# A change to a kernel

A Trainium2 kernel in raw Bass. Each change is traced through the code before it is run; then its result is given, and at the end why.

## The inputs

From the reference program:

~~~python
D_MODEL = 2048
BATCH = 1
SEQ = 256
DEPTH = 1
MEM_LEN = 256
CHUNK = 64
EPS = 1e-6
GLA_HEADS = 4
GLA_DK = D_MODEL // 16
GLA_DV = D_MODEL // 8
GLA_QK = GLA_HEADS * GLA_DK
GLA_V = GLA_HEADS * GLA_DV
GLA_RANK = 16
GLA_TAU = 16.0
GDN_HEADS = 8
GDN_DK = D_MODEL // 16
GDN_DV = D_MODEL // 16
GDN_QK = GDN_HEADS * GDN_DK
GDN_V = GDN_HEADS * GDN_DV
CONV_W = 4
XA_HEADS = 4
XA_DH = D_MODEL // 8
XA_W = XA_HEADS * XA_DH
N_BRANCH = 3
D_FF = ((8 * D_MODEL // 3 + 255) // 256) * 256
IN_SIZES = (GLA_QK, GLA_QK, GLA_V, GLA_RANK, GLA_V,
            2 * GDN_QK + GDN_V, GDN_HEADS, GDN_HEADS, GDN_V,
            XA_W, N_BRANCH * D_MODEL)
W_IN_COLS = sum(IN_SIZES)
kernel_name = "hybrid_gla_gdn_memxattn_macaron"
_drawn_inputs = setup_inputs
def setup_inputs(seed: int = 0) -> dict:
    key = jax.random.key(seed)
    ks = iter(list(jax.random.split(key, 40)))
    L = DEPTH
    def dense(shape, fan_in):
        return jax.random.normal(next(ks), shape, jnp.float32) * (fan_in ** -0.5)
    def gain(n):
        return 1.0 + 0.02 * jax.random.normal(next(ks), (L, n), jnp.float32)
    x = jax.random.normal(next(ks), (BATCH, SEQ, D_MODEL), jnp.float32)
    mem = jax.random.normal(next(ks), (BATCH, MEM_LEN, D_MODEL), jnp.float32)
    dt = jnp.exp(jax.random.uniform(next(ks), (L, GDN_HEADS), jnp.float32,
                                    jnp.log(1e-3), jnp.log(1e-1)))
    gdn_dt_bias = dt + jnp.log(-jnp.expm1(-dt))
    gdn_a_log = jnp.log(jax.random.uniform(next(ks), (L, GDN_HEADS), jnp.float32, 1.0, 16.0))
    return {
        "x": x,
        "mem": mem,
        "n_ffn1_pre": gain(D_MODEL),
        "w_ffn1_gu": dense((L, D_MODEL, 2 * D_FF), D_MODEL),
        "w_ffn1_down": dense((L, D_FF, D_MODEL), D_FF),
        "n_ffn1_post": gain(D_MODEL),
        "n_mix_pre": gain(D_MODEL),
        "w_in": dense((L, D_MODEL, W_IN_COLS), D_MODEL),
        "gla_w_lr2": dense((L, GLA_RANK, GLA_QK), GLA_RANK),
        "gla_b_lr": 0.1 * jax.random.normal(next(ks), (L, GLA_QK), jnp.float32),
        "gla_norm": gain(GLA_DV),
        "gdn_conv": dense((L, CONV_W, 2 * GDN_QK + GDN_V), CONV_W),
        "gdn_a_log": gdn_a_log,
        "gdn_dt_bias": gdn_dt_bias,
        "gdn_norm": gain(GDN_DV),
        "mem_norm": gain(D_MODEL),
        "w_mem_kv": dense((L, D_MODEL, 2 * XA_W), D_MODEL),
        "w_up_gla": dense((L, GLA_V, D_MODEL), GLA_V),
        "w_up_gdn": dense((L, GDN_V, D_MODEL), GDN_V),
        "w_up_xa": dense((L, XA_W, D_MODEL), XA_W),
        "w_out": dense((L, D_MODEL, D_MODEL), D_MODEL),
        "n_mix_post": gain(D_MODEL),
        "n_ffn2_pre": gain(D_MODEL),
        "w_ffn2_gu": dense((L, D_MODEL, 2 * D_FF), D_MODEL),
        "w_ffn2_down": dense((L, D_FF, D_MODEL), D_FF),
        "n_ffn2_post": gain(D_MODEL),
    }
def setup_inputs(seed=0):
    import zlib
    import numpy as np
    out = dict(_drawn_inputs(seed))
    spreads = {}
    factors = {'n_ffn1_pre': 2.868,
     'n_ffn1_post': 4.085,
     'gla_norm': 132.684,
     'gdn_norm': 132.445,
     'mem_norm': 29.717,
     'n_mix_post': 3.944,
     'n_ffn2_pre': 18.825,
     'n_ffn2_post': 93.76,
     'gla_b_lr': 2.807}
    for name, (base, spread) in spreads.items():
        noise = np.random.default_rng([zlib.crc32(name.encode()), seed]).standard_normal(out[name].shape)
        drawn = base * np.exp(spread * noise) if base else spread * noise
        out[name] = __import__('jax').numpy.asarray(drawn.astype(out[name].dtype))
    for name, factor in factors.items():
        out[name] = (out[name] * factor).astype(out[name].dtype)
    return out
~~~

## The kernel

This version passes the check below. Parts that the changes do not touch are left out, as marked.

~~~python
import math
import concourse.bass as bass
from concourse import mybir
from contextlib import ExitStack
D = 2048
SEQ = 256
P = 128
NT = SEQ // P
D_FF = ((8 * D // 3 + 255) // 256) * 256
CW = 512
UK = 2
RING = 4
# ... lines 13 to 18 left out
GLA_QK, GLA_V, RANK = GLA_H * GLA_DK, GLA_H * GLA_DV, 16
# ... lines 20 to 36 left out
KT_D = D // P
# ... lines 38 to 47 left out
UB, QB = {}, {}
# ... lines 49 to 61 left out
T_X, T_U, T_M3, T_H2 = 0, 4, 8, 9
# ... lines 63 to 71 left out
def hybrid_layer(nc, a, out, h_dram, mk_dram, mv_dram):
# ... lines 73 to 79 left out
    with ExitStack() as ctx:
        def sb(name, shape, dt=fp32):
            return ctx.enter_context(nc.sbuf_tensor(name, shape, dt))
        def overlay(*groups):
# ... lines 84 to 95 left out
            sb("held_" + groups[0][0][0], [P, most // 4])
            return made
        sems = {}
        def sem(name):
            if name not in sems:
                sems[name] = ctx.enter_context(nc.semaphore(name))
            return sems[name]
        def once(name):
            for of, names in ONCE.items():
                if name in names:
                    return sem(of), names.index(name) + 1
        raw = sb("raw", [P, RING, UK, CW])
        whi = sb("whi", [P, RING, UK, CW], f32r)
        wlo = sb("wlo", [P, RING, UK, CW], f32r)
        ov = overlay(
            [("act_hi", [P, KT_F, SEQ], f32r), ("act_lo", [P, KT_F, SEQ], f32r)],
            [("u_hi", [P, KT_D, SEQ], f32r), ("u_lo", [P, KT_D, SEQ], f32r),
# ... lines 113 to 126 stand in the diff
        ov = overlay(
            [("x_hi", [P, KT_D, SEQ], f32r), ("x_lo", [P, KT_D, SEQ], f32r)],
            [("below_mt", [P, 12, SEQ], fp32), ("m_turned", [P, NT * CW], fp32), ("below_ms", [P, 12, SEQ], fp32),
             ("m_swapped", [P, NT * CW], fp32)],
            [("sq", [P, 8, P], fp32), ("decT", U4, fp32), ("dec", U4, fp32), ("zb", U4, fp32),
             ("kbn", [P, 2, P], fp32), ("kend", [P, 2, P], fp32), ("qe", [P, 2, P], fp32),
# ... lines 133 to 139 left out
        zbh, zbl, sqh, sql = (ov[k] for k in ("zbh", "zbl", "sqh", "sql"))
        x_hi, x_lo = ov["x_hi"], ov["x_lo"]
        m_turned, m_swapped = ov["m_turned"][:, :], ov["m_swapped"][:, :]
        block_res, block_post = (None, res_mix, ov["res_ffn2"]), (None, post_mix, ov["post_ffn2"])
        sq, decT, dec, zb, kbn, kend, qe = (ov[k] for k in ("sq", "decT", "dec", "zb", "kbn", "kend", "qe"))
        zg, gqk, cb, xqT, ge, gq = (ov[k] for k in ("zg", "gqk", "cb", "xqT", "ge", "gq"))
        att, rg, mkh, mvh = (ov[k] for k in ("att", "rg", "mkh", "mvh"))
# ... lines 147 to 149 left out
        ov = overlay(
# ... lines 151 to 153 left out
        nat, res, pr, yr, gates = (ov[k] for k in ("nat", "res", "pr", "yr", "gates"))
# ... lines 155 to 175 left out
        masks = sb("masks", [P, 8, P])
        ident = masks[:, 0, :]
        onesr = sb("onesr", [P, P], f32r)
        ones = onesr[:, :].bitcast(fp32)
        ghr = sb("ghr", [P, NT, GDN_H], f32r)
        tri = sb("tri", [P, P])
        lowA = sb("lowA", [P, P])
        highB = sb("highB", [P, P])
        lev = masks[:, 1:8, :]
        blk = sb("blk", [P, 6, P], mybir.dt.bfloat16)
        vecT = sb("vecT", [P, 4 * KT_D + 4])
        convT = sb("convT", [P, TAPS, 3, GDN_H])
        gnorm = sb("gnorm", [P, GLA_DV])
        dnorm = sb("dnorm", [P, GDN_D])
        small = sb("small", [P, NT, 32])
        alog = sb("alog", [P, GDN_H])
        dtb = sb("dtb", [P, GDN_H])
        st = sb("st", [P, 7, NT, GDN_H])
        stw = sb("stw", [P, 4, NT, GDN_H])
        gs = sb("gs", [P, 14, 2])
# ... lines 196 to 201 stand in the diff
        rsw = sb("rsw", [P, 7, NT])
        rs = sb("rs", [P, 7, NT])
        bias_c = sb("bias_c", [P, 1])
        mx = sb("mx", [P, 4, NT])
        oss = sb("oss", [P, 4])
        gss = sb("gss", [P, NT])
        lr2g = sb("lr2g", [RANK, P])
        ov = overlay([("junk", [P, CW], mybir.dt.bfloat16)], [("lrT", [RANK, SEQ], fp32)])
        junk, lrT = ov["junk"], ov["lrT"]
        acc = ctx.enter_context(nc.psum_tensor("acc", [P, 2, NT, CW], fp32))
        mix = ctx.enter_context(nc.psum_tensor("mix", [P, 4, CW], fp32))
# ... lines 213 to 223 left out
        x_v, mem_v, out_v = tok(a["x"][0]), tok(a["mem"][0]), tok(out[0])
        h_v = tok(h_dram)
        mk_v = mk_dram.rearrange("(k p) m -> p k m", p=P)
        mv_v = tok(mv_dram)
        hi_ready, lo_ready, unit_used = sem("hi_ready"), sem("lo_ready"), sem("unit_used")
        raw_full = [sem(f"raw_full{s}") for s in range(RING)]
        acc_out = [sem("acc_out0"), sem("acc_out1")]
        t_done, t_hi, t_lo = sem("t_done"), sem("t_hi"), sem("t_lo")
        def half_tiles(count):
            return 2 * count
# ... lines 234 to 237 left out
        def swap_quarters(dst, src, done):
            for j in range(4):
                for q in range(4):
                    nc.gpsimd.dma_start(dst[32 * j:32 * j + 32, q * 256:(q + 1) * 256],
                                        src[32 * q:32 * q + 32, j * 256:(j + 1) * 256]).then_inc(done, 16)
# ... lines 243 to 257 left out
        def _(sp):
            def load(n, j, pieces):
# ... lines 260 to 263 left out
                for src in pieces:
# ... lines 265 to 267 left out
                    sp.dma_start(raw[:, s, :, col:col + w], src).then_inc(raw_full[s], inc)
# ... lines 269 to 299 left out
            sp.dma_start(vec[0:KT_D, :], a["n_ffn1_pre"].rearrange("o (k p) -> (o k) p", p=P)).then_inc(sem("gain_in"), 16)
# ... lines 301 to 329 left out
        def _(pl):
# ... lines 331 to 345 left out
            for k, name in enumerate(("n_mix_pre", "mem_norm", "n_ffn2_pre"), 1):
                pl.dma_start(vec[k * KT_D:(k + 1) * KT_D, :], rows(a[name])).then_inc(sem("vecs_in"), 16)
            pl.dma_start(vec[4 * KT_D:4 * KT_D + 4, :], rows(a["gla_b_lr"])).then_inc(sem("vecs_in"), 16)
# ... lines 349 to 374 left out
            for dst, src in ((gnorm[:, :], a["gla_norm"].broadcast_to([P, GLA_DV])),
# ... lines 376 to 378 left out
                pl.dma_start(dst, src).then_inc(sem("small_in"), 16)
            def rsqrt(k, half=False, t=None):
# ... lines 381 to 384 left out
                pl.tensor_scalar(rsw[:, k, ts], ssum[:, k, ts], f / D, f * EPS, ALU.mult, ALU.add).then_inc(sem("norm_mean"), 1)
# ... lines 386 to 390 left out
            def fetch(c):
                if c == 0:
                    pl.wait_ge(unit_used, UB["mem"])
# ... lines 394 to 401 left out
            def swap_rows(r, dst, src, before):
# ... lines 403 to 405 left out
                swap_quarters(dst, src, rows_swapped(r)[0])
            rsqrt(R_X)
            pl.engine_nop().then_inc(sem("act_lo"), 1)
            for c in range(4):
# ... lines 410 to 413 left out
                if c >= 2:
                    swap_rows(R_MEMORY + c - 2, swapped, turned, c - 2)
                    pl.wait_ge(sem("squared"), 8 * R_MEM + 2 * (c - 1))
# ... lines 417 to 426 left out
                    fetch(c + 2)
            rsqrt(R_H1)
            pl.wait_ge(unit_used, UB["mem"])
            w_all = a["w_in"][0].rearrange("(k p) n -> p k n", p=P)
            pl.dma_start(wsm[:, :, 0:RANK], w_all[:, :, IN_LR:IN_LR + RANK]).then_inc(sem("wsm_in"), 16)
# ... lines 432 to 441 stand in the diff
                pl.wait_ge(sem("out_turned"), g + 2)
                if g:
                    pl.wait_ge(sem("out_lo"), g)
                swap_quarters(o_swapped, o_turned, sem("out_swapped"))
            for g in range(NG):
                groups_done(pl, g)
                pl.dma_start(mkh[:, :, :], mk_v[:, ds(g * 2, 2), :]).then_inc(sem("mkv_in"), 16)
# ... lines 449 to 452 left out
                for dst, o in ((zbh, 10), (zbl, 12)):
                    ins = pl.tensor_tensor(dst[:, :, :].rearrange("p (h t) n -> p h t n", t=NT),
# ... lines 455 to 466 left out
                for l in range(1, 7):
                    dst, src = lleft[l - 1].rearrange("p (u b m) -> p u b m", u=4, m=1 << l), halves(lmat, l, 0)
                    if l == 1:
                        one = ones[:, 0:P // 2].rearrange("p (b m) -> p b m", m=1 << l).unsqueeze(1)
                        pl.tensor_tensor(dst, src, one.broadcast_to([P, 4, P // 4, 2]), ALU.mult).then_inc(sem("lleft_ready"), 1)
                    else:
                        pl.tensor_copy(dst, src).then_inc(sem("lleft_ready"), 1)
# ... lines 474 to 491 left out
        def _(pe):
            def unit(n, j, hi, lo, k0, par, first, last, before):
                s = j % RING
                pe.wait_ge(lo_ready, n + 1)
                if first and (not isinstance(before, int) or before > 0):
                    pe.wait_ge(acc_out[par], before)
# ... lines 498 to 510 left out
            def front(f, q):
                n0, tq = UB[f"gu{f + 1}"], (T_X, T_H2)[f]
                if f == 1:
                    pe.wait_ge(acc_out[0], q)
                for t in range(NT):
                    for j in range(SKEW):
# ... lines 517 to 519 left out
                        else:
                            pe.wait_ge(t_lo, half_tiles(tq) + j + 1)
# ... lines 522 to 547 left out
            def transposed(tq, src, pair, free=0):
                if not isinstance(tq, int) or tq - free > 0:
                    pe.wait_ge(t_lo, half_tiles(tq - free))
# ... lines 551 to 555 left out
            def gu(f, i, first):
                base, q = UB[f"gu{f + 1}"], QB[f"gu{f + 1}"] // 2
                def between(j):
                    if first and j < U_D - 1:
                        pe.wait_ge(t_lo, half_tiles((T_X, T_H2)[f]) + j + 2)
                    if first and f == 0 and j == U_D:
                        pe.wait_ge(sem("vecs_in"), 5 * 16)
                        nc.tensor.transpose(mix[:, 3, 0:4 * KT_D + 4], vec[:, :], ident[0:4 * KT_D + 4, 0:4 * KT_D + 4])
                        nc.tensor.transpose(mix[:, 3, P:P + TAPS * 24], convn[:, :],
                                            ident[0:TAPS * 24, 0:TAPS * 24]).then_inc(sem("vecT_done"), 1)
                if first:
                    front(f, q)
                    pe.wait_ge(t_lo, half_tiles((T_X, T_H2)[f]) + SKEW + 1)
# ... lines 569 to 580 left out
            def second_rows(f, c):
# ... lines 582 to 586 left out
                for blk in range(4):
                    ins = nc.tensor.transpose(v[:, blk, P:2 * P], nat[:, 1, c * CW + blk * P:c * CW + (blk + 1) * P], ident)
# ... lines 589 to 595 left out
            def down(f):
                base, q = UB[f"down{f + 1}"], QB[f"down{f + 1}"] // 2
# ... lines 598 to 607 left out
                            back(at(base, i, 2 * U_F, half * U_F), half * U_F, U_F, act_hi, act_lo, half)
            def memory():
                base, q = UB["mem"], QB["mem"] // 2
                def between(j):
                    j += 2 * U_D * i
                    if j in (3, 5, 7, 9):
# ... lines 614 to 629 stand in the diff
                        chunk(at(base, i, 2 * U_D, half * U_D), half * U_D, U_D, x_hi, x_lo, half, q + i, between)
            def small_steps(j):
# ... lines 632 to 645 stand in the diff
                    for t in range(NT):
                        ins = nc.tensor.transpose(mix[0:RANK, 1, t * P:(t + 1) * P], small[:, t, 0:RANK], ident)
                    ins.then_inc(once("lrT_done")[0], 1)
                if j == 7:
                    pe.wait_ge(*once("logdecay"))
                    av = st[:, 0].rearrange("p t h -> p (t h)")
                    nc.tensor.matmul(mix[:, 2, 0:16], tri[:, :], av, start=True, stop=True)
                    nc.tensor.matmul(mix[:, 2, 16:32], ones[:, :], av, start=True, stop=True).then_inc(once("gsum_done")[0], 1)
            def mixer_steps(slot, g):
# ... lines 655 to 657 left out
                qp = QB["proj"] // 2
                need = lambda name, n=None: pe.wait_ge(sem(name), g + 1 if n is None else n)
                if j == 0:
                    groups_done(pe, g)
                    pe.wait_ge(acc_out[0], qp + g * 2 + 1)
                    pe.wait_ge(acc_out[1], qp + g * 2 + 1)
                    for b in range(3):
                        for h in range(2):
                            for t in range(NT):
                                o = (b % 2) * 256 + h * P
                                ins = nc.tensor.transpose(mix[:, b, h * SEQ + t * P:h * SEQ + (t + 1) * P],
                                                          pr[:, b // 2, t, o:o + P], ident)
# ... lines 670 to 675 left out
                if j == 2:
                    need("qexp_ready")
                    need("dexp_ready")
                    pe.wait_ge(acc_out[1], qp + g * 2 + 2)
# ... lines 680 to 746 left out
                if j == 9:
                    need("xa_lo", g + 2)
                    pe.wait_ge(acc_out[0], qp + g * 2 + 2)
# ... lines 750 to 768 left out
                if j == 20:
                    need("pairs_ready")
                    nc.tensor.transpose(m4(3)[:, 1, :], pairs[:, 0, :], ident).then_inc(sem("pairs_turned"), 1)
# ... lines 772 to 822 left out
            def output():
                def between(j):
# ... lines 825 to 827 left out
                    if j == 5:
                        pe.wait_ge(t_lo, half_tiles(T_M3 + 1))
# ... lines 830 to 836 left out
            nc.tensor.transpose(mix[:, 3, 0:KT_D], vec[0:KT_D, :], ident[0:KT_D, 0:KT_D]).then_inc(sem("vecT_done"), 1)
# ... lines 838 to 847 left out
            pe.wait_ge(t_lo, half_tiles(T_U + 4))
# ... lines 849 to 862 left out
        def _(ac):
            act = nc.scalar.activation
            def split(n, per_i, j):
# ... lines 866 to 870 left out
                act(whi[:, s], raw[:, s], ACT.Copy).then_inc(hi_ready, 1)
# ... lines 872 to 876 left out
            def squares(k, c, src):
                for t in range(NT):
                    n = 8 * k + 2 * c + t
                    if n:
                        ac.wait_ge(sem("squared"), n)
                    act(junk[:, :], src[:, t, :], ACT.Square, accum_out=ssp[:, k, t, c:c + 1]).then_inc(sem("squared"), 1)
            def square_rows(n, b, t):
# ... lines 884 to 888 left out
                ac.wait_ge(sem("squared"), 8 * k + 6 + t)
                act(junk[:, :], acc[:, 1, t, :], ACT.Square, accum_out=ssp[:, k, t, 3:4]).then_inc(sem("squared"), 1)
            def square_product(n, par, b, c):
                k = (None, R_OUT, R_D2)[b]
                ac.wait_ge(unit_used, n + 1)
                for t in range(NT):
                    ac.wait_ge(sem("squared"), 8 * k + 2 * c + t)
                    if t == 1:
                        ac.wait_ge(sem("taken"), 8 * (b - 1) + 2 * c + 1)
                    act(junk[:, :], acc[:, par, t, :], ACT.Square, accum_out=ssp[:, k, t, c:c + 1]).then_inc(sem("squared"), 1)
# ... lines 899 to 909 left out
            def upper(tq, dst, pair, gain=None, scale=1.0):
                v = mix[:, 2 * pair:2 * pair + 2, :].rearrange("p b (k s) -> p (b k) s", s=SEQ)
                ac.wait_ge(t_done, tq + 1)
                if gain is None:
                    act(dst, v, ACT.Copy, scale=scale).then_inc(t_hi, 2)
# ... lines 915 to 921 left out
            def upper_act(n, dst):
                ac.wait_ge(sem("act_swapped"), 256 * n + 256)
                act(blocks(dst), swapped.rearrange("p (q b l) -> p b q l", q=4, l=32), ACT.Copy).then_inc(sem("act_hi"), 1)
# ... lines 925 to 928 left out
            def take_out(n, par, dst, k):
# ... lines 930 to 932 left out
                ins.then_inc(acc_out[par], 1)
            def gu(f, i, first):
                n0, q = UB[f"gu{f + 1}"], QB[f"gu{f + 1}"] // 2
                def tasks(j):
# ... lines 937 to 941 left out
                    if first and f == 0 and j == U_D:
                        ac.wait_ge(sem("vecT_done"), 2)
                        act(vecT[:, KT_D:], mix[:, 3, KT_D:4 * KT_D + 4], ACT.Copy).then_inc(sem("vecT_ready"), 1)
                        act(convT[:, :, :, :].rearrange("p a b c -> p (a b c)"), mix[:, 3, P:P + TAPS * 24],
                            ACT.Copy).then_inc(sem("vecT_ready"), 1)
# ... lines 947 to 949 left out
                    if j == U_D - 1:
                        if first:
                            ac.wait_ge(sem("norm_rs"), norm_at((R_X, R_H2)[f]))
                            ac.wait_ge(t_lo, half_tiles((T_X, T_H2)[f] + 4))
# ... lines 954 to 956 left out
                        if not first:
                            ac.wait_ge(acc_out[1], q + i)
                        for t in range(NT):
                            ins = act(nat[:, t, 0:CW], acc[:, 0, t, :], ACT.Silu, scale=rs[:, (R_X, R_H2)[f], t:t + 1])
                        ins.then_inc(acc_out[0], 1)
# ... lines 962 to 964 left out
            def down(f):
                n0, q = UB[f"down{f + 1}"], QB[f"down{f + 1}"] // 2
                def tasks(j):
# ... lines 968 to 973 left out
                    if f == 0 and j + 2 * U_F * i - MEM_TIME in MEM_AT:
                        c = MEM_AT.index(j + 2 * U_F * i - MEM_TIME)
                        ac.wait_ge(*rows_swapped(R_MEMORY + c))
                        upper_turned(x_hi[:, 4 * c:4 * c + 4, :], swapped, 2 * KT_D + 4 * c, sem("rows_hi"))
                    if f == 0 and i == 1 and j in (5, 8):
                        ac.wait_ge(acc_out[j // 8], q + 1)
                        squares(R_D1, j // 8, nat[:, :, j // 8 * CW:(j // 8 + 1) * CW])
                    if j % U_F == U_F - 1:
                        par = j // U_F
                        c = 2 * i + par
                        if f == 0 and i == 1:
                            ac.wait_ge(acc_out[par], q + i + 1)
# ... lines 986 to 993 left out
            def memory():
                def tasks(j):
                    if j in (3, 5, 7, 9):
                        c = (j - 3) // 2
                        ac.wait_ge(unit_used, UB["mem"])
                        upper(T_U + c, u_hi[:, 4 * c:4 * c + 4, :], c % 2, KT_D + 4 * c)
                    if j in (4, 6, 8, 10):
                        c = (j - 4) // 2
                        squares(R_H1, c, nat[:, :, c * CW:(c + 1) * CW])
# ... lines 1003 to 1023 stand in the diff
                ins.then_inc(sem("st_act"), 1)
                stc[0] += 1
                ac.wait_ge(sem("st_act"), stc[0])
# ... lines 1027 to 1033 stand in the diff
                    for t in range(NT):
                        ins = act(small[:, t, :], mix[:, 1, t * 32:(t + 1) * 32], ACT.Copy, scale=rs[:, R_H1, t:t + 1])
                    ins.then_inc(once("small_out")[0], 1)
                    ac.wait_ge(*once("small_out"))
                    act(stw[:, 0], small[:, :, RANK:RANK + GDN_H], ACT.Tanh, scale=0.5).then_inc(once("tanh_b")[0], 1)
                if j == 3:
                    ac.wait_ge(*once("lrT_done"))
                    act(lrT[:, :], mix[0:RANK, 1, 0:SEQ], ACT.Copy).then_inc(once("lrT_ready")[0], 1)
# ... lines 1042 to 1051 left out
            def mixer_steps(slot, g):
# ... lines 1053 to 1056 left out
                qp = QB["proj"] // 2
                if j == 0:
# ... lines 1059 to 1061 left out
                    for b in range(3):
                        for h in range(2):
                            ins = act(conv[:, 2 * b + h, :], mix[:, b, h * SEQ:(h + 1) * SEQ], ACT.Copy,
# ... lines 1065 to 1069 left out
                if j == 2:
# ... lines 1071 to 1074 left out
                    act(xqT[:, :, :], m2(3), ACT.Copy).then_inc(sem("xq_ready"), 1)
                    need("conv_done", g * 3 + 1)
                    act(conv[:, 0:2, :], conv[:, 0:2, :], ACT.Silu).then_inc(sem("conv_silu"), 1)
                if j == 3:
# ... lines 1079 to 1085 left out
                    act(sqh[:, :, :], sq[:, :, :], ACT.Copy).then_inc(sem("sq_hi"), 1)
# ... lines 1087 to 1099 left out
                if j == 6:
# ... lines 1101 to 1106 left out
                    act(probT[:, :, :], m2(3), ACT.Copy).then_inc(sem("probT_ready"), 1)
                if j == 7:
                    need("xa_o")
                    act(o_hi[:, 2, ds(g * 2, 2), :], m2(3), ACT.Copy).then_inc(sem("xa_hi"), 1)
                if j == 9:
                    need("gla_in")
                    act(gqk[:, 0, :], m2(3)[:, 0, :], ACT.Copy, scale=GLA_DK ** -0.5)
                    act(gqk[:, 1, :], m2(3)[:, 1, :], ACT.Copy).then_inc(sem("gqk_ready"), 1)
# ... lines 1115 to 1121 left out
                for l in range(1, 7):
                    if j == 6 + 2 * l:
                        need("ux_done", g * 7 + l + 1)
                        act(tinv, m4(2)[:, 0:2, :], ACT.Copy).then_inc(sem("tinv_ready"), 1)
# ... lines 1126 to 1132 left out
                if j == 19:
                    need("gla_s", g * 4 + 4)
                    act(bias_c[:, :], cb[:, 0, P - 1:P], ACT.Copy, scale=1.0 / GLA_TAU).then_inc(sem("bias_c"), 1)
# ... lines 1136 to 1138 left out
                if j == 20:
                    need("gdn_uw")
                    act(wTn, m4(2)[:, 0:2, :], ACT.Copy).then_inc(sem("wT_ready"), 1)
                if j == 21:
                    need("gla_x")
                    act(attx, mix[:, 3, 0:P], ACT.Copy).then_inc(sem("attx_ready"), 1)
                    need("gdn_s")
                    act(state, m4(1)[:, 0:2, :], ACT.Copy).then_inc(sem("state_ready"), 1)
# ... lines 1147 to 1172 left out
            def group(g, mixed, last=None):
                def tasks(j):
# ... lines 1175 to 1180 left out
                    if j in TAKE_AT:
                        c = TAKE_AT.index(j)
                        if mixed is None and c == 0:
                            ac.wait_ge(sem("h_stored"), 4 * 16)
                            ac.wait_ge(t_lo, half_tiles(T_U + 4))
# ... lines 1186 to 1209 left out
            def up(p):
                def tasks(j):
                    if j % U_O == 0:
                        k = j // U_O
                        if k == 0:
                            ac.wait_ge(acc_out[1], QB[f"gates{p}"] // 2 + 3)
# ... lines 1216 to 1239 left out
            act(vecT[:, 0:KT_D], mix[:, 3, 0:KT_D], ACT.Copy).then_inc(sem("vecT_ready"), 1)
            ac.wait_ge(sem("vecT_ready"), 1)
            for s in range(RING):
# ... lines 1243 to 1245 left out
                act(whi[:, s], raw[:, s], ACT.Copy).then_inc(hi_ready, 1)
# ... lines 1247 to 1269 left out
        def _(ve):
            tt, stt, ts = nc.vector.tensor_tensor, nc.vector.scalar_tensor_tensor, nc.vector.tensor_scalar
            def split(n, j):
                s = j % RING
                ve.wait_ge(hi_ready, n + LOOK + 1)
                tt(wlo[:, s], raw[:, s], whi[:, s].bitcast(fp32), ALU.subtract).then_inc(lo_ready, 1)
# ... lines 1276 to 1280 left out
            def lower(tq, dst, dst_hi, pair, gain=None, scale=None):
                v = mix[:, 2 * pair:2 * pair + 2, :].rearrange("p b (k s) -> p (b k) s", s=SEQ)
                hi = dst_hi.bitcast(fp32)
                if gain is not None:
                    for half in range(2):
                        ve.wait_ge(t_hi, half_tiles(tq) + half + 1)
# ... lines 1287 to 1289 left out
                        ins.then_inc(t_lo, 1)
                    return
                ve.wait_ge(t_hi, half_tiles(tq + 1))
# ... lines 1293 to 1296 left out
                ins.then_inc(t_lo, 2)
# ... lines 1298 to 1300 left out
            def lower_rows(f, c, t):
                v = mix[:, 2 * c:2 * c + 2, :].rearrange("p b (k s) -> p (b k) s", s=SEQ)
                rows, gain = slice(t * P, (t + 1) * P), (0, 3 * KT_D)[f] + 4 * c
                for half in range(2):
                    if t == 0:
                        ve.wait_ge(sem("first_hi"), 4 * f + 2 * c + half + 1)
                    else:
                        ve.wait_ge(t_hi, half_tiles((T_X, T_H2)[f] + c) + half + 1)
# ... lines 1309 to 1311 left out
                    ins.then_inc(sem("first_lo") if t == 0 else t_lo, 1)
            def norm_sum(k, t=None):
                ts = slice(0, NT) if t is None else slice(t, t + 1)
                ve.wait_ge(sem("squared"), 8 * k + 8 - (t == 0))
                nc.vector.tensor_reduce(ssum[:, k, ts], ssp[:, k, ts], AXX, ALU.add).then_inc(sem("norm_sum"), 1)
# ... lines 1317 to 1321 left out
                    ve.wait_ge(sem("taken"), 8 * b - 1 + t)
                ins = stt(nat[:, t, cs], nat[:, t, cs], rs[:, k, t:t + 1], block_res[b][:, t, cs], ALU.mult, ALU.add)
                ins.then_inc(sem("h_first" if t == 0 else "h_ready"), 1)
            def residual(b, k, c):
# ... lines 1326 to 1333 left out
                tt(nat[:, :, cs], nat[:, :, cs], res[:, c % 2], ALU.add).then_inc(sem("h_ready"), 1)
            def gu(f, i, first):
                n0, q = UB[f"gu{f + 1}"], QB[f"gu{f + 1}"] // 2
                k = (R_X, R_H2)[f]
                def tasks(j):
# ... lines 1339 to 1349 left out
                    if j == 2 * U_D - 1:
# ... lines 1351 to 1353 left out
                        ve.wait_ge(acc_out[0], q + i + 1)
                        for t in range(NT):
                            ins = stt(nat[:, t, CW:2 * CW], acc[:, 1, t, :], rs[:, k, t:t + 1], nat[:, t, 0:CW], ALU.mult, ALU.mult)
                        ins.then_inc(acc_out[1], 1)
                slots(n0, i, 2 * U_D, tasks)
            def take_rows(n, b, t):
                k, cs = (None, R_OUT, R_D2)[b], slice(3 * CW, 4 * CW)
                if t == 0:
# ... lines 1362 to 1370 stand in the diff
                ve.wait_ge(acc_out[1], ready)
                if f == 1:
                    ve.wait_ge(sem("h_stored"), 8 * 16)
                for t in range(NT):
                    ins = nc.vector.transpose(turned.rearrange("p (j k t l) -> p t k j l", j=4, t=NT, l=32)[:, t],
                                              nat[:, t, CW:2 * CW].rearrange("p (k j l) -> p k j l", j=4, l=32))
                ins.then_inc(sem("act_turned"), 1)
            def lower_act(n, dst, hi):
                ve.wait_ge(sem("act_hi"), n + 1)
                v = lambda t: t.rearrange("p k (t q l) -> p (k t) q l", t=NT, l=32)
                tt(v(dst), swapped.rearrange("p (q b l) -> p b q l", q=4, l=32), v(hi).bitcast(fp32),
                   ALU.subtract).then_inc(sem("act_lo"), 1)
            def turn_rows(dst, src, done):
                for t in range(NT):
                    ins = nc.vector.transpose(dst.rearrange("p (j k t l) -> p t k j l", j=4, t=NT, l=32)[:, t],
                                              src[:, t, :].rearrange("p (k j l) -> p k j l", j=4, l=32))
                ins.then_inc(done, 1)
            def lower_turned(dst, hi, src, gain, done):
                for k in range(4):
                    for t in range(NT):
                        scale = 0.5 if gain is None else vecT[:, gain + k:gain + k + 1]
                        ins = stt(by_token(dst)[:, k, t], by_block(src)[:, k, t], scale, by_token(hi)[:, k, t].bitcast(fp32),
                                  ALU.mult, ALU.subtract)
                ins.then_inc(done, 1)
            def take_product(n, par, b, c):
                ve.wait_ge(unit_used, n + 1)
                cs = slice(c * CW, (c + 1) * CW)
                if b == 0:
                    nc.vector.tensor_copy(nat[:, :, cs], acc[:, par]).then_inc(acc_out[par], 1)
# ... lines 1400 to 1402 left out
                tt(nat[:, 1, cs], acc[:, par, 1, :], block_post[b][:, cs], ALU.mult).then_inc(sem("taken"), 1)
                ve.wait_ge(sem("squared"), 8 * (None, R_OUT, R_D2)[b] + 2 * c + 1)
                tt(nat[:, 0, cs], acc[:, par, 0, :], block_post[b][:, cs], ALU.mult).then_inc(sem("taken"), 1)
                ve.wait_ge(sem("taken"), 8 * (b - 1) + 2 * c + 2)
                ve.wait_ge(sem("squared"), 8 * (None, R_OUT, R_D2)[b] + 2 * c + 2)
                nc.vector.engine_nop().then_inc(acc_out[par], 1)
            def down(f):
                n0, q = UB[f"down{f + 1}"], QB[f"down{f + 1}"] // 2
                def tasks(j):
# ... lines 1412 to 1421 left out
                    if f == 0 and j + 2 * U_F * i - MEM_TIME in MEM_AT:
# ... lines 1423 to 1425 left out
                        lower_turned(x_lo[:, rows, :], x_hi[:, rows, :], swapped, 2 * KT_D + 4 * c, sem("rows_lo"))
# ... lines 1427 to 1432 left out
            def memory():
                def tasks(j):
                    if j == 0:
                        norm_sum(R_D1)
                    if j in (1, 3, 5, 7):
                        residual(0, R_D1, (j - 1) // 2)
                    if j in (3, 5, 7, 9):
                        c = (j - 3) // 2
                        rows = slice(4 * c, 4 * c + 4)
# ... lines 1442 to 1450 stand in the diff
                    ve.wait_ge(*once("tanh_b"))
                    ts(st[:, 2], stw[:, 0], 0.5, 0.5, ALU.mult, ALU.add).then_inc(once("beta")[0], 1)
                    tt(stw[:, 1], small[:, :, RANK + GDN_H:32], dtb[:, :].unsqueeze(1).broadcast_to([P, NT, GDN_H]),
                       ALU.add).then_inc(once("a_bias")[0], 1)
                if j == 4:
                    ve.wait_ge(*once("softplus"))
                    stt(stw[:, 2], stw[:, 1], 0.0, stw[:, 2], ALU.max, ALU.add).then_inc(once("softplus_sum")[0], 1)
# ... lines 1458 to 1464 left out
                    tt(st[:, 6], st[:, 0], ghr[:, :, :].bitcast(fp32), ALU.subtract).then_inc(once("g_lo")[0], 1)
                    ve.wait_ge(*once("g_lo"))
                if j == 8:
# ... lines 1468 to 1471 left out
                    tt(stw[:, 0], mix[:, 2, 16:32].rearrange("p (t h) -> p t h", t=NT), st[:, 1], ALU.subtract).then_inc(once("g_rest")[0], 1)
# ... lines 1473 to 1475 left out
            def mixer_steps(slot, g):
# ... lines 1477 to 1490 left out
                if j == 0:
# ... lines 1492 to 1494 left out
                    nc.vector.tensor_copy(blr[:, :], vecT[:, ds(g + 4 * KT_D, 1)]).then_inc(sem("group_consts"), 1)
# ... lines 1496 to 1508 left out
                if j == SPLIT_SUMS:
                    need("sq_hi")
                    tt(sql[:, :, :], sq[:, :, :], sqh[:, :, :].bitcast(fp32), ALU.subtract).then_inc(sem("sq_split"), 1)
# ... lines 1512 to 1532 left out
                if j == 6:
# ... lines 1534 to 1539 left out
                    tt(attnT, m4(0), decT[:, :, :], ALU.mult).then_inc(sem("l_ready"), 1)
                    need("qexp_ready")
                    tt(qe[:, :, :], conv[:, 0:2, P:2 * P], qe[:, :, :], ALU.mult).then_inc(sem("qe_ready"), 1)
# ... lines 1543 to 1553 left out
                for l in range(7):
                    if l == 0 and j == 7:
                        need("ux_done", g * 7 + 1)
                        tt(zb[:, :, :], m4(0), lev[:, 0, :].unsqueeze(1).broadcast_to([P, 4, P]), ALU.mult).then_inc(sem("z_ready"), 1)
                        need("z_ready", g * 7 + 1)
                        tt(xinv, ident.unsqueeze(1).broadcast_to([P, 4, P]), zb[:, :, :], ALU.subtract).then_inc(sem("x_ready"), 1)
# ... lines 1560 to 1564 left out
                    if l and j == 7 + 2 * l:
                        need("xz_done", g * 6 + l)
                        upper = halves(xinv, l, 1)
                        tt(upper, upper, m4(1)[:, 0:2, :].rearrange("p h (t b m) -> p (h t) b m", t=NT, m=1 << l),
                           ALU.subtract).then_inc(sem("x_ready"), 1)
                        if l < 6:
                            left(l + 1)
                if j == 8:
                    need("xa_hi")
                    tt(o_lo[:, 2, ds(g * 2, 2), :], m2(3), o_hi[:, 2, ds(g * 2, 2), :].bitcast(fp32), ALU.subtract).then_inc(sem("xa_lo"), 1)
                if j == 10:
                    need("lsl", g * 2 + 1)
                    ts(lsn, mix[:, 3, 0:SEQ], blr[:, 0:1], 0.0, ALU.add, ALU.min).then_inc(sem("lsn_ready"), 1)
# ... lines 1578 to 1585 left out
                for n in range(4):
# ... lines 1587 to 1594 left out
                    if j == 13 + 2 * n:
# ... lines 1596 to 1600 left out
                        if n == 3:
                            need("att_ready", g * 4 + 4)
                            tt(pairs[:, 0, :], pairs[:, 0, :], pairs[:, 1, :], ALU.add).then_inc(sem("pairs_ready"), 1)
# ... lines 1604 to 1614 left out
                if j == 20:
# ... lines 1616 to 1618 left out
                    tt(att1, m4(3)[:, 1, :], tri[:, :], ALU.mult).then_inc(sem("att_upper"), 1)
                    need("att_upper")
                    tt(att[:, 1], att[:, 1], own, ALU.add).then_inc(sem("att_sum"), 1)
                    need("gxe_ready")
                    tt(gq[:, 0, 0:P], gqk[:, 0, P:2 * P], ge[:, 0, 0:P], ALU.mult)
                    tt(gq[:, 0, P:2 * P], gqk[:, 1, 0:P], ge[:, 0, P:2 * P], ALU.mult).then_inc(sem("gx_ready"), 1)
# ... lines 1625 to 1631 left out
                if j == 23:
                    need("gsq_ready")
                    nc.vector.tensor_reduce(gss[:, :], gq[:, :, :], AXX, ALU.add).then_inc(sem("gss_ready"), 1)
                    need("osq_ready")
                    nc.vector.tensor_reduce(oss[:, :], osq[:, :, :], AXX, ALU.add).then_inc(sem("oss_ready"), 1)
# ... lines 1637 to 1690 left out
            def up(p):
                def tasks(j):
                    if j % U_O == U_O - 1:
# ... lines 1694 to 1697 left out
                        if br == 0:
                            if n:
                                ve.wait_ge(sem("rows_turned"), R_MIXED + n)
                            stt(msum[:, :, :], gates[:, k], 1.0, acc[:, k % 2], ALU.add, ALU.mult).then_inc(acc_out[k % 2], 1)
                        else:
                            stt(mtmp[:, :, :], gates[:, k], 1.0, acc[:, k % 2], ALU.add, ALU.mult).then_inc(acc_out[k % 2], 1)
                            ve.wait_ge(acc_out[k % 2], QB[f"up{p}"] // 2 + k // 2 + 1)
# ... lines 1705 to 1793 left out
~~~

## The check

Each version is built for the chip and then run in the instruction-level simulator with its race detector on. The run must end, and the outputs must be finite and agree with the reference within bounds. A version can fail by a data race, a semaphore race, a deadlock, NaN or inf, wrong values, a read of memory that it has not written, or a refusal by the build. The simulator fills memory that was never written with NaN and refuses most reads of bytes that still belong to an earlier tile. The race detector takes semaphore waits and drains, with what follows from them, as order. Queue order serves between TensorE's matmuls and transposes, except in the row-tile case below; on another engine it does not order a compute instruction's write after an earlier compute instruction's read, whatever the distance. It also counts as data races, when nothing orders them, two engines on one PSUM bank and 32-partition quadrant, reads included; two matmuls from different row tiles of one tiling mode into one bank and quadrant; and two Pool instructions in which different Q7 cores both read or both write the same 16 partitions, the cores being counted from each operand's start partition. A wait on an engine's compute instruction covers its earlier compute instructions. Most reads of SBUF or PSUM bytes last written under another tensor's name are refused, padding included.

## Change 1, to the kernel above

~~~diff
--- before.py
+++ after.py
@@ -113,14 +113,15 @@
              ("o_hi", [P, 3, KT_O, SEQ], f32r), ("o_lo", [P, 3, KT_O, SEQ], f32r),
              ("msum", [P, NT, CW], fp32), ("mtmp", [P, NT, CW], fp32)],
             [("below", [P, 2 * KT_D, SEQ], fp32), ("mkn", [P, NT, CW], fp32), ("mvn", [P, NT, CW], fp32),
-             ("mkT", [P, 4, SEQ], fp32), ("wsm", [P, KT_D, 32], fp32), ("wsmh", [P, KT_D, 32], f32r),
-             ("wsml", [P, KT_D, 32], f32r), ("small_T", [32, SEQ], fp32)],
+             ("mkT", [P, 4, SEQ], fp32), ("wsm", [P, KT_D, 32], fp32), ("wsm2", [P, KT_D, 64], f32r),
+             ("small_T", [64, SEQ], fp32)],
             [("below_post", [P, 80, SEQ], fp32), ("post_a", [P, 2, CW], fp32)],
             [("res_mix", [P, NT, D], fp32), ("post_mix", [P, D], fp32)],
             [("vec", [4 * KT_D + 4, P], fp32), ("convn", [TAPS * 24, P], fp32)])
         act_hi, act_lo, u_hi, u_lo = ov["act_hi"], ov["act_lo"], ov["u_hi"], ov["u_lo"]
         o_hi, o_lo, msum, mtmp = ov["o_hi"], ov["o_lo"], ov["msum"], ov["mtmp"]
-        mkn, mvn, mkT, wsm, wsmh, wsml = (ov[k] for k in ("mkn", "mvn", "mkT", "wsm", "wsmh", "wsml"))
+        mkn, mvn, mkT, wsm, wsm2 = (ov[k] for k in ("mkn", "mvn", "mkT", "wsm", "wsm2"))
+        wsmh, wsml = wsm2[:, :, 0:32], wsm2[:, :, 32:64]
         small_T, vec, convn, post_a = ov["small_T"], ov["vec"], ov["convn"], ov["post_a"]
         res_mix, post_mix = ov["res_mix"], ov["post_mix"]
         U4 = [P, 4, P]
@@ -196,6 +197,7 @@
         cwg = sb("cwg", [P, TAPS * 3, 2])
         blr = sb("blr", [P, 1])
         cst = sb("cst", [P, 2])
+        fold = sb("fold", [64, 32])
         halfn = sb("halfn", [P, NT])
         ssp = sb("ssp", [P, 7, NT, 4])
         ssum = sb("ssum", [P, 7, NT])
@@ -432,10 +434,14 @@
             pl.dma_start(wsm[:, :, RANK:32], w_all[:, :, IN_B:IN_B + 2 * GDN_H]).then_inc(sem("wsm_in"), 16)
             for i in range(2):
                 pl.wait_ge(sem("mk_ready"), i + 1)
-                pl.dma_start(mk_v[:, 4 * i:4 * i + 4, :], mkT[:, :, :]).then_inc(sem("mk_stored"), 16)
+                src = mkT[:, :, :].rearrange("p k (j t l) -> p (k j) t l", t=NT, l=32)
+                for q in range(4):
+                    for t in range(NT):
+                        dst = mk_dram[i * CW:(i + 1) * CW, t * P + q * 32:t * P + (q + 1) * 32].rearrange("(b r) m -> r b m", r=32)
+                        pl.dma_start(dst, src[32 * q:32 * q + 32, :, t, :]).then_inc(sem("mk_stored"), 16)
                 pl.wait_ge(acc_out[1], QB["mem"] // 2 + i + 1)
                 pl.dma_start(mv_v[:, :, i * CW:(i + 1) * CW], mvn[:, :, :]).then_inc(sem("mv_stored"), 16)
-            pl.wait_ge(sem("mk_stored"), 2 * 16)
+            pl.wait_ge(sem("mk_stored"), 16 * 16)
             pl.wait_ge(sem("mv_stored"), 2 * 16)
             pl.wait_ge(unit_used, UB["proj"])
             def swap_out(g):
@@ -614,16 +620,6 @@
                         c = (j - 3) // 2
                         pe.wait_ge(sem("h_ready"), c + 1)
                         transposed(T_U + c, nat[:, :, c * CW:(c + 1) * CW], c % 2, min(c, 1))
-                    if j in (12, 25):
-                        pe.wait_ge(acc_out[0], q + j // 16 + 1)
-                        pe.wait_ge(t_lo, half_tiles(T_U + 4))
-                        if j == 25:
-                            pe.wait_ge(sem("mk_ready"), 1)
-                        v = mix[:, 2:4, :].rearrange("p b (k s) -> p (b k) s", s=SEQ)
-                        for blk in range(4):
-                            for t in range(NT):
-                                ins = nc.tensor.transpose(v[:, blk, t * P:(t + 1) * P], mkn[:, t, blk * P:(blk + 1) * P], ident)
-                        ins.then_inc(sem("mk_done"), 1)
                 pe.wait_ge(sem("rows_lo"), R_MEMORY + 4)
                 for i in range(2):
                     for half in range(2):
@@ -632,14 +628,15 @@
                 if j == 0:
                     pe.wait_ge(*once("wsm_lo"))
                     for k in range(KT_D):
-                        for m, (x, w) in enumerate(((u_hi, wsmh), (u_hi, wsml), (u_lo, wsmh))):
-                            ins = nc.tensor.matmul(mix[0:32, 0, 0:SEQ], w[:, k, :], x[:, k, :],
-                                                   start=k == 0 and m == 0, stop=k == KT_D - 1 and m == 2)
+                        for m, x in enumerate((u_hi, u_lo)):
+                            ins = nc.tensor.matmul(mix[0:64, 0, 0:SEQ], wsm2[:, k, :], x[:, k, :],
+                                                   start=k == 0 and m == 0, stop=k == KT_D - 1 and m == 1)
                     ins.then_inc(once("small_done")[0], 1)
                 if j == 1:
                     pe.wait_ge(*once("small_T_ready"))
                     for t in range(NT):
-                        ins = nc.tensor.transpose(mix[:, 1, t * 32:(t + 1) * 32], small_T[:, t * P:(t + 1) * P], ident[0:32, 0:32])
+                        ins = nc.tensor.matmul(mix[:, 1, t * 32:(t + 1) * 32], small_T[:, t * P:(t + 1) * P], fold[:, :],
+                                               start=True, stop=True)
                     ins.then_inc(once("small_rows")[0], 1)
                 if j == 3:
                     pe.wait_ge(*once("small_out"))
@@ -1003,21 +1000,16 @@
                     if j == SPLIT_SMALL:
                         ac.wait_ge(sem("small_in"), 4 * 16)
                         ac.wait_ge(sem("wsm_in"), 2 * 16)
-                        act(wsmh[:, :, :], wsm[:, :, :], ACT.Copy).then_inc(once("wsm_hi")[0], 1)
+                        act(wsmh, wsm[:, :, :], ACT.Copy).then_inc(once("wsm_hi")[0], 1)
                     if j % U_D == U_D - 1:
                         c = j // U_D
                         if c == 0:
                             ac.wait_ge(sem("norm_rs"), norm_at(R_MEM))
                         if c == 2:
-                            ac.wait_ge(sem("mk_done"), 1)
+                            ac.wait_ge(sem("mk_ready"), 1)
                         if c == 3:
                             ac.wait_ge(sem("mv_stored"), 16)
                         take_out(UB["mem"] + j, c % 2, (mkn, mvn)[c % 2][:, :, :], R_MEM)
-                    if j in (12, 25):
-                        ac.wait_ge(sem("mk_done"), 1 + j // 16)
-                        if j == 25:
-                            ac.wait_ge(sem("mk_stored"), 16)
-                        act(mkT[:, :, :], mix[:, 2:4, :].rearrange("p b (k s) -> p (b k) s", s=SEQ), ACT.Copy).then_inc(sem("mk_ready"), 1)
                 slots(UB["mem"], 0, 4 * U_D, tasks)
             stc = [0]
             def st_step(ins):
@@ -1027,7 +1019,7 @@
             def small_steps(j):
                 if j == 0:
                     ac.wait_ge(*once("small_done"))
-                    act(small_T[:, :], mix[0:32, 0, 0:SEQ], ACT.Copy).then_inc(once("small_T_ready")[0], 1)
+                    act(small_T[:, :], mix[0:64, 0, 0:SEQ], ACT.Copy).then_inc(once("small_T_ready")[0], 1)
                 if j == 2:
                     ac.wait_ge(sem("norm_rs"), norm_at(R_H1))
                     ac.wait_ge(*once("small_rows"))
@@ -1362,9 +1354,11 @@
                     ve.wait_ge(sem("first_half"), b)
                 else:
                     ve.wait_ge(unit_used, n + 1)
-                ve.wait_ge(sem("squared"), 8 * k + 6 + t + 1)
+                if t == 0:
+                    ve.wait_ge(sem("squared"), 8 * k + 6 + t + 1)
                 tt(nat[:, t, cs], acc[:, 1, t, :], block_post[b][:, cs], ALU.mult).then_inc(sem("taken"), 1)
                 if t == 1:
+                    ve.wait_ge(sem("squared"), 8 * k + 6 + t + 1)
                     ve.wait_ge(sem("taken"), 8 * b)
                     nc.vector.engine_nop().then_inc(acc_out[1], 1)
             def turn(f, n, ready):
@@ -1442,9 +1436,18 @@
                         lower(T_U + c, u_lo[:, rows, :], u_hi[:, rows, :], c % 2, KT_D + 4 * c)
                     if j == 11:
                         norm_sum(R_H1)
+                    if j in (12, 25):
+                        ve.wait_ge(acc_out[0], QB["mem"] // 2 + j // 16 + 1)
+                        if j == 25:
+                            ve.wait_ge(sem("mk_stored"), 8 * 16)
+                        v = mkT[:, :, :].rearrange("p k (j t l) -> p t k j l", t=NT, l=32)
+                        for t in range(NT):
+                            ins = nc.vector.transpose(v[:, t], mkn[:, t, :].rearrange("p (k j l) -> p k j l", j=4, l=32))
+                        ins.then_inc(sem("mk_ready"), 1)
                     if j == SPLIT_SMALL:
                         ve.wait_ge(*once("wsm_hi"))
-                        tt(wsml[:, :, :], wsm[:, :, :], wsmh[:, :, :].bitcast(fp32), ALU.subtract).then_inc(once("wsm_lo")[0], 1)
+                        tt(fold[:, :], ident[0:64, 0:32], ident[0:64, 32:64], ALU.add)
+                        tt(wsml, wsm[:, :, :], wsmh.bitcast(fp32), ALU.subtract).then_inc(once("wsm_lo")[0], 1)
                 slots(UB["mem"], 0, 4 * U_D, tasks)
             def small_steps(j):
                 if j == 2:
~~~

### Trace

1. Diff in order.
   - Overlay: `wsmh`/`wsml` become halves of `wsm2` [P,16,64] f32r; `small_T` grows from 32 to 64 partitions.
   - New `fold` [64,32].
   - Pool: each mk store becomes eight DMAs; the final wait becomes 16*16.
   - PE `memory`: the `mk_done` transposes into mix banks 2 and 3 go, with their waits.
   - PE small step 0: two matmuls per k into `mix[0:64, 0, 0:SEQ]`. Step 1: transpose becomes a matmul with `fold`.
   - ACT: `wsmh` operand; c == 2 waits `mk_ready`; the `mkT` copy goes; `small_T` takes 64 rows.
   - DVE `take_rows`: for t == 1 the `squared` wait moves behind the `tt`.
   - DVE `memory`: 32x32 transposes `mkn` to `mkT`, and `fold` is built.

2. Overlay bytes. Per partition the two old tiles were 16*32*4 = 2048 each; `wsm2` is 16*64*4 = 4096. `small_T` is still 1024, so nothing behind it moves. `fold` adds 128 bytes.

3. Is `mkT` right after DVE's transposes? The view `p k (j t l) -> p t k j l` puts (j,t,l) at 64j+32t+l. A Vector transpose works in 32x32 blocks, as the Trainium skill's VectorE page says, so `mkT[32q+r, k, j, t, l]` = `mkn[32q+l, t, 128k+32j+r]`: token 128t+32q+l, feature 128k+32j+r. The store reads `src[32q:32q+32, :, t, :]` with b = 4k+j (strides 256 and 64 merge, since 4*64 = 256). It writes row 512i+32b+r, column 128t+32q+l. With 32b = 128k+32j this is the intended feature and token, e.g. q=3, t=1, k=3, j=3, r=31, l=31: row 511, column 255. The layout closes.

4. Do the mk counts close? Eight DMAs of 16 give 128 per i and 256 in all, which is 16*16. DVE at j == 25 waits 8*16. The i=1 DMAs sit behind `mk_ready` 2, which DVE raises only after that wait, so only the first eight can meet 128. ACT's c == 2 `take_out` (U_D = 8, so j = 23) waits `mk_ready` 1, which DVE raises after reading `mkn`. DVE j == 12 waits `acc_out[0]` q+1, raised by ACT at j = 7; at 25 it waits q+2, raised at 23. Pool i=0 needs `mk_ready` 1, then `acc_out[1]` q+1 from ACT j = 15. No cycle appears among these. DVE's first write of `mkT` comes after mem's c = 0 take-out, as ACT's did, hence after the matmuls that read the aliased operands of the earlier stage.

5. What went with the removed PE block? It waited `acc_out[0]` and `t_lo` to protect mix banks 2 and 3 for its own transposes, which are gone too. The printed `pe.wait_ge(t_lo, half_tiles(T_U + 4))` at line 848 remains for PE's later work. No loss is visible.

6. Small projection. Rows 0-31 gather wsmh·(u_hi+u_lo) and rows 32-63 wsml·(u_hi+u_lo); the extra lo·lo term only refines. The start flag is set at k=0, m=0 alone, and one group covers partitions 0-63, two quadrants of bank 0. Quadrant 1 is newly written: earlier users of that bank are the T_U tiles, whose lower halves are read out before `u_lo` can serve, covered by `t_lo`. `fold[r,c]` = I[r,c]+I[r,32+c] is 1 at r=c and r=32+c, so `small_T.T @ fold` adds the halves: [64,128] by [64,32] gives [128,32], both fp32.

7. Is `fold` ordered before PE reads it? DVE writes it just ahead of the `wsm_lo` instruction. PE waits `wsm_lo` in step 0, and the wait covers DVE's earlier instruction. Both `ident` inputs start at partition 0, so quadrants agree. All 64 rows of `small_T` come from ACT's new 64-row copy behind `small_done`. Closed.

8. `take_rows`. `acc` is [P,2,NT,512] fp32, so each `acc[:, 1, t, :]` is 2048 bytes: one bank, four quadrants. ACT's row squaring is
   `ac.wait_ge(sem("squared"), 8 * k + 6 + t)` then `act(junk[:, :], acc[:, 1, t, :], ACT.Square, ...)`, raising `squared` to 8k+7 for t=0 and 8k+8 for t=1.
   DVE t=0 still waits 8k+7 before its `tt`, so bank (1,0) is serial.
   DVE t=1 now waits `unit_used` n+1, reads `acc[:, 1, 1, :]` in the `tt`, and only then waits 8k+8.
   What orders that read against ACT's t=1 Square?

9. Candidates tested. `unit_used` says PE finished; ACT's Square also depends on the finished product, so this releases both together. DVE's earlier 8k+7 wait covers ACT's t=0 Square, not the t=1 one. The t=0 `norm_sum` waits `8 * k + 8 - (t == 0)` = 8k+7, again one short. Could ACT wait for DVE instead, as `square_product` does with `taken` 8*(b-1)+2*c+1? There DVE takes t=1 first on purpose. In the row path the second take is `taken` 8b; before the change that take waited for `squared` 8k+8, so an ACT Square waiting for 8b would have hung the passing version. `square_rows` is untouched, so ACT does not wait for it. The order Square-then-take rested on the moved line.

10. Does the later wait help? It precedes only the `engine_nop` that raises `acc_out[1]`, so it protects PE's next write to the bank, not the two readers from each other. Both only read, but the Trainium skill's PSUM page counts a ScalarE read beside a VectorE read in one bank and quadrant as a collision, and the check counts reads too. Caller lines of `take_rows` are left out; a t=1 `norm_sum` (8k+8) placed ahead of the take would restore order, and this cannot be seen.

11. Weighing. The mk path, its counts, `fold` and the 64-row product all close. The open fault is ACT's Square and DVE's `tt` on bank `acc[:, 1, 1, :]`, for b = 1 and again b = 2, with no printed order. The forecast is a PSUM bank conflict reported by the race detector, the small doubt being the unseen caller.

Verdict before the run: it fails with a data race (chance of passing: 8 in 100).

### Result

The version failed with a data race.

~~~text
PsumBankConflict: PSUM bank conflict (core 0): Activation READ(acc) and the earlier DVE READ(acc) both use PSUM bank 3, partitions 0-31, and nothing orders them: the earlier instruction is DVE instruction #1378 and engine Activation is only synchronized with DVE instructions through #1371.
Prior Instruction I-15555 : DVE TensorTensor wait:S[unit_used]>=600 out=[dt.float32@nat_set+3584:[[4096, 128], [1, 512]]] in=[dt.float32@acc_set+1536:[[2048, 128], [1, 512]], dt.float32@post_mix_set+1536:[[2048, 128], [1, 512]]] op=AluOpType.mult  update:S[taken]++1
Current Instruction I-13002 : ACT Activation wait:S[squared]>=39 out=[dt.bfloat16@junk_set:[[512, 128], [1, 512]], dt.float32@ssp_set+39:[[56, 128], [1, 1]]] in=[dt.float32@acc_set+1536:[[2048, 128], [1, 512]], 0, 1, 0] func=ActivationFunctionType.Square  update:S[squared]++1
~~~

## Trying a fix

Step 8 found this fault. The current ACT Square waits `squared` 39 = 8*4+6+1, so it is t=1 of `R_OUT` and raises 40. The earlier DVE `tt`, waiting `unit_used` 600, reads the same `acc_set+1536`, bank 3, and must wait for that 40.

~~~diff
--- before.py
+++ after.py
@@ -1355,9 +1355,7 @@
                 else:
                     ve.wait_ge(unit_used, n + 1)
-                if t == 0:
-                    ve.wait_ge(sem("squared"), 8 * k + 6 + t + 1)
+                ve.wait_ge(sem("squared"), 8 * k + 6 + t + 1)
                 tt(nat[:, t, cs], acc[:, 1, t, :], block_post[b][:, cs], ALU.mult).then_inc(sem("taken"), 1)
                 if t == 1:
-                    ve.wait_ge(sem("squared"), 8 * k + 6 + t + 1)
                     ve.wait_ge(sem("taken"), 8 * b)
                     nc.vector.engine_nop().then_inc(acc_out[1], 1)
~~~

DVE again waits for `squared` 8k+7 or 8k+8 before each row take, so both Squares precede the reads, for b = 1 and b = 2. That order passed before, and no count changes, so no new deadlock is expected. The memory stage ran ahead of this conflict without a report. What remains is the numerical check of the `fold` product and the turned `mkT`, which the traced layouts support. Chance of passing: 91 in 100.

The patched version passed the check.

The run confirms that the patch cures the fault: DVE's t = 1 take follows ACT's second Square again, and the race detector finds nothing more. The values of the `fold` product and the turned `mkT` agree with the reference. The patched version was not run on a chip. The patch takes back the `take_rows` hunk and its overlap of the two reads, and keeps the rest of the change. No other printed place needs mending.

## Why change 1 failed

The rule is in the check and in the Trainium skill's PSUM page: two engines on one bank and quadrant collide, even read against read. Before the change, the t = 1 `squared` wait ahead of the `tt` kept the pair apart. By that page a chip is harmed where the reads overlap in time: `PSUM_COLLISION`, status 1004, wrong data. Whether they would overlap on a chip was not tried.

The trace in hindsight. Steps 8 and 9 decided it, and they hold.

Step 5 is false in "waited `acc_out[0]` and `t_lo` to protect mix banks 2 and 3": the `acc_out[0]` wait, for q + 1 and q + 2, ordered the transposes after ACT's `take_out` into `mkn`; `t_lo` guarded the banks. The block also waited `mk_ready` 1 at j = 25.

Step 10 rested on left-out caller lines; the result settles that nothing there orders the t = 1 reads for b = 1. The b = 2 call named by step 11 was not shown to fail, as the report stops at b = 1; the patched version has the wait ahead of both.

To carry over. When a semaphore wait is moved behind an instruction that accesses PSUM, check which other engine reads or writes the same bank and quadrant, and whether what remains still orders the two accesses, in either direction; two reads count as a collision.
